# A change to a kernel

A Trainium2 kernel in raw Bass. Each change is traced through the code before it is run; then its result is given, and at the end why.

## The inputs

From the reference program:

~~~python
D_MODEL = 1024
BATCH = 1
SEQ = 512
DEPTH = 2
DEC_BATCH = 8
DEC_SEQ = 4
PAST_LEN = 256
PAGE_SIZE = 128
N_A = DEPTH // 2
N_B = DEPTH - N_A
MEM_LEN = 256
MEM_HEADS = 4
MEM_W = D_MODEL // 4
MEM_HD = MEM_W // MEM_HEADS
C_A = D_MODEL - MEM_W
CONV_A_WIDTH = 31
DIFF_HD = 64
DIFF_VD = 2 * DIFF_HD
DIFF_HEADS = (D_MODEL - MEM_W) // DIFF_VD
DIFF_QW = DIFF_HEADS * 2 * DIFF_HD
DIFF_KVW = DIFF_HEADS * DIFF_VD
FFN_CONV_WIDTH = 3
D_FF = ((8 * D_MODEL // 3 + 255) // 256) * 256
Q_BLOCK = 128
EPS = 1e-6
LN_EPS = 1e-5
NEG_INF = -1e30
kernel_name = 'yoco_conformer_diffattn_memxattn_step'
~~~

The reference program's inputs, by name, type and shape:

~~~text
x_prompt: float32 [1, 512, 1024]
x_sample: float32 [8, 4, 1024]
mem_prompt: float32 [1, 256, 1024]
cache_mem_k: float32 [2, 8, 256, 4, 64]
cache_mem_v: float32 [2, 8, 256, 4, 64]
state_conv_a: float32 [1, 8, 30, 768]
state_ffn_conv: float32 [2, 8, 2, 2816]
cache_k: float32 [20, 128, 6, 128]
cache_v: float32 [20, 128, 6, 128]
page_table: int32 [8, 2]
norm_mix: float32 [2, 1024]
norm_ffn: float32 [2, 1024]
norm_mem: float32 [2, 1024]
w_mem_kv: float32 [2, 1024, 512]
mem_q_norm: float32 [2, 64]
mem_k_norm: float32 [2, 64]
w_in_a: float32 [1, 1024, 1792]
conv_a_w: float32 [1, 31, 768]
conv_a_b: float32 [1, 768]
ln_a_g: float32 [1, 768]
ln_a_b: float32 [1, 768]
w_out_a: float32 [1, 1024, 1024]
norm_kv: float32 [1024]
w_kv: float32 [1024, 1536]
k_norm: float32 [2, 64]
w_in_b: float32 [1, 1024, 1024]
q_norm: float32 [1, 2, 64]
lambdas: float32 [1, 4, 64]
subln_g: float32 [1, 128]
w_out_b: float32 [1, 1024, 1024]
w_up: float32 [2, 1024, 5632]
ffn_conv_w: float32 [2, 3, 2816]
ffn_conv_b: float32 [2, 2816]
w_down: float32 [2, 2816, 1024]
~~~

## The kernel

This version passes the check below. Parts that the changes do not touch are left out, as marked.

~~~python
import math
from contextlib import ExitStack
import concourse.bass as bass
from concourse import mybir
F32 = mybir.dt.float32
F32R = mybir.dt.float32r
I32 = mybir.dt.int32
ALU = mybir.AluOpType
ACT = mybir.ActivationFunctionType
AX = mybir.AxisListType
P = 128
D = 1024
KD = D // P
NPR = 512
DB, DS = 8, 4
NSA = DB * DS
T = NPR + NSA
HT = T // 2
QB = NPR // P
# ... lines 20 to 55 left out
def build(nc, a):
    ctx = ExitStack()
    with ctx:
        def sem(name):
            return ctx.enter_context(nc.semaphore(name))
# ... lines 61 to 172 left out
        ynat, e = place("y_rows_out", [P, 2, QB, P], at=e)
        ysam, _ = place("y_sample_out", [NSA, D], at=e)
        acc = [ctx.enter_context(nc.psum_tensor(f"acc{i}", [P, 2, 512], F32)) for i in range(2)]
        psX = ctx.enter_context(nc.psum_tensor("psX", [P, 2, 512], F32))
        psT = ctx.enter_context(nc.psum_tensor("psT", [P, 2, 512], F32))
        ld_const, ld_rows, ld_state, ld_mem = (sem(n) for n in ("ld_const", "ld_rows", "ld_state", "ld_mem"))
        ld_x = [sem(f"ld_x{i}") for i in range(2)]
        w_loaded = [sem(f"w_loaded{i}") for i in range(4)]
        w_hi_ready, w_lo_ready = sem("w_hi_ready"), sem("w_lo_ready")
        mm_done = sem("mm_done")
        acc_free = sem("acc_free")
        setup_filled, setup_drained = sem("setup_filled"), sem("setup_drained")
        zeroed = sem("zeroed")
        sq_ready, sq_used = sem("sq_ready"), sem("sq_used")
        turned, var_ready, sd_ready = sem("turned"), sem("var_ready"), sem("sd_ready")
        xg_hi, xg_lo, xb_h, xb_l = sem("xg_hi"), sem("xg_lo"), sem("xb_h"), sem("xb_l")
        mg_h, mg_l = sem("mg_h"), sem("mg_l")
        tile_ev, tile_pe, qk_done = sem("tile_ev"), sem("tile_pe"), sem("qk_done")
        sig_ready, conv_step = sem("sig_ready"), sem("conv_step")
        taps_hi, taps_lo, glu_ready, cu_h, cu_l, diag_ready, diag_used, taps_summed = (sem(n) for n in (
            "taps_hi", "taps_lo", "glu_ready", "glu_hi_ready", "glu_lo_ready", "diag_ready", "diag_used", "taps_summed"))
        conv_total = sem("conv_total")
        ln_mean, ln_m, ln_c, ln_n, ln_y, ln_hi = (sem(n) for n in (
            "ln_mean", "ln_m", "ln_c", "ln_n", "ln_y", "ln_hi"))
        cm_hi, cm_lo = sem("cm_hi"), sem("cm_lo")
        ma_S, ma_nb, ma_exp, ma_p, ma_T, ma_aT, ma_pv, ma_o = (sem("ma_" + n) for n in (
            "scores", "max", "exp", "probs", "turned", "copied", "pv", "out"))
        mc_k, mc_v, qm_zero, qm_ready = sem("mc_k"), sem("mc_v"), sem("qm_zero"), sem("qm_ready")
        ms_T, ms_kc, ms_S = sem("ms_turned"), sem("ms_copied"), sem("ms_scores")
        mx_nb, mx_exp, mx_p, mx_T, mx_aT, mx_pv, mx_o = (sem("mx_" + n) for n in (
            "max", "exp", "probs", "turned", "copied", "pv", "out"))
        at_S, at_nb, at_exp, at_p, at_T, at_aT, at_pv, at_O = (sem("at_" + n) for n in (
            "scores", "max", "exp", "probs", "turned", "copied", "pv", "out"))
        kp_ld = [sem(f"kp_ld{i}") for i in range(2)]
        vp_ld = [sem(f"vp_ld{i}") for i in range(2)]
        ld_pt = sem("ld_pt")
        qp_zero, qp_ready, kn_ready = sem("qp_zero"), sem("qp_ready"), sem("kn_ready")
        ds_T, ds_kc, ds_S, ds_nb, ds_exp, ds_p, ds_A, ds_a, ds_pv, ds_row, ds_rc, ds_rT, ds_o = (sem("ds_" + n) for n in (
            "turned", "copied", "scores", "max", "exp", "probs", "folded", "fold_copied", "pv", "rows", "rows_copied",
            "rows_turned", "out"))
        sb_sq, sb_sum, sb_read = sem("sb_squared"), sem("sb_summed"), sem("sb_read")
        kn_T, kn_c = sem("kn_turned"), sem("kn_copied")
        mk_T, mk_c = sem("mk_turned"), sem("mk_copied")
        ct_T, ct_c = sem("ct_turned"), sem("ct_copied")
        conv_ready, gelu_ready, u_ready, uhi_ready, ulo_ready = (sem(n) for n in (
            "gate_conv_ready", "gelu_ready", "u_ready", "uhi_ready", "ulo_ready"))
        ft_T, ft_c = sem("ft_turned"), sem("ft_copied")
        y_T, y_c = sem("y_turned"), sem("y_copied")
        ld_lam, lam_sum, lam_exp = sem("ld_lam"), sem("lam_sum"), sem("lam_exp")
# ... lines 222 to 227 stand in the diff
        blk = cst[:, C_BLK:C_BLK + P]
        col, put, nrow = {}, [], [0]
        def param(name, src, n):
            col[name] = nrow[0]
            done = 0
            while done < n:
                r = nrow[0] + done
                k = min(n - done, P - r % P)
                put.append((r, k, src, done))
                done += k
            nrow[0] += n
        param("norm_mix", a["norm_mix"].rearrange("l (c p) -> (l c) p", p=P), 16)
        param("norm_ffn", a["norm_ffn"].rearrange("l (c p) -> (l c) p", p=P), 16)
        param("norm_mem", a["norm_mem"].rearrange("l (c p) -> (l c) p", p=P), 16)
        param("norm_kv", a["norm_kv"].rearrange("(c p) -> c p", p=P), 8)
        param("conv_a_b", a["conv_a_b"].rearrange("l (c p) -> (l c) p", p=P), CC)
        param("ln_a_g", a["ln_a_g"].rearrange("l (c p) -> (l c) p", p=P), CC)
        param("ln_a_b", a["ln_a_b"].rearrange("l (c p) -> (l c) p", p=P), CC)
        param("conv_a_w", a["conv_a_w"].rearrange("l t (c p) -> (l t c) p", p=P), TAPS * CC)
        param("ffn_conv_w", a["ffn_conv_w"].rearrange("l t (c p) -> (l t c) p", p=P), 2 * FTAPS * FC)
        param("ffn_conv_b", a["ffn_conv_b"].rearrange("l (c p) -> (l c) p", p=P), 2 * FC)
        param("k_norm", a["k_norm"].rearrange("(o c) d -> o (c d)", o=1), 1)
        param("q_norm", a["q_norm"].rearrange("o c d -> o (c d)"), 1)
        param("subln", a["subln_g"], 1)
        param("mem_q", None, 2)
        param("mem_k", None, 2)
        NROW = nrow[0]
        def pcol(name, i=0, rows_=slice(0, P)):
            return pT[rows_, col[name] + i:col[name] + i + 1]
        def pcol_at(name, i):
            return pT[:, bass.ds(i + col[name], 1)]
        SQ = dict(n0=0, mem=8, tA=16, ln=22, n1=28, n2=36, tB=44, n3=58)
        RT = dict(n0=0, mem=1, ln=2, n1=3, n2=4, n3=5)
        PARAMS_AT = KD // 2
        tiles = {}
        for s in [S_MEM - 2, S_MEM - 1] + list(range(S_MEM, S_MEM + 8)) + list(range(S_B, S_B + 20)):
            if s < S_MEM:
                kind = "q"
            elif s < S_MEM + 8:
                kind = "k" if (s - S_MEM) % 4 < 2 else "v"
            else:
                kind = "kvq"[(s - S_B) % 3] if s < S_B + 18 else "q"
            nq = sum(1 for v in tiles.values() if v[0] != "v")
            tiles[s] = (kind, len(tiles), nq if kind != "v" else None)
        def sq_index(s):
            nq = tiles[s][2]
            return SQ["tA"] + nq if s < S_B else SQ["tB"] + nq - 6
# ... lines 275 to 304 left out
        def _(sp):
            sp.dma_start(cst[:, :], a["consts"]).then_inc(ld_const, 16)
            x_rows = a["x_prompt"].rearrange("o (i p) n -> (o p) i n", p=P)
            sp.dma_start(xnat[0:NSA, QB, :], a["x_sample"].rearrange("b t n -> (b t) n")).then_inc(ld_x[0], 16)
            sp.dma_start(xnat[:, 0:QB, 0:512], x_rows[:, :, 0:512]).then_inc(ld_x[0], 16)
            for r, k, src, done in put:
                if src is not None:
                    sp.dma_start(rows[r % P:r % P + k, r // P, :], src[done:done + k, :]).then_inc(ld_rows, 16)
                    continue
            for name in ("mem_q", "mem_k"):
                r = col[name]
                assert r // P == (r + 1) // P
                for h in range(2):
                    sp.dma_start(rows[r % P:r % P + 2, r // P, h * MHD:(h + 1) * MHD],
                                 a[name + "_norm"]).then_inc(ld_rows, 16)
            sp.dma_start(xnat[:, 0:QB, 512:D], x_rows[:, :, 512:D]).then_inc(ld_x[1], 16)
            def load(s, src, kb=KD):
                if not isinstance(s, int) or s >= 4:
                    sp.wait_ge(w_lo_ready, s - 3)
                slot = s % 4 if isinstance(s, int) else slot_of[0]
                sp.dma_start(wraw[:, slot, 0:kb * P].rearrange("p (k n) -> p k n", n=P), src).then_inc(w_loaded[slot], 16)
            slot_of = [0]
            def block_cols(w, m, k0=0, kb=KD):
                return w[k0 * P:(k0 + kb) * P, m * P:(m + 1) * P].rearrange("(k p) n -> p k n", p=P)
            win, wmem = a["w_in_a"][0], a["w_mem_kv"]
            for s in range(S_IN, S_MEM):
                m = s // 2 + CC * (s % 2) if s < 2 * CC else s
                load(s, block_cols(win, m))
                if s == 1:
                    sp.dma_start(crow[0:120, :, :], a["state_conv_a"][0].rearrange("(g b) t n -> (b t) g n", g=2)
                                 ).then_inc(ld_state, 16)
                    sp.dma_start(frow[:, :], a["state_ffn_conv"].rearrange("l b r n -> (l b r) n")).then_inc(ld_state, 16)
                    sp.dma_start(lamin[:, :, :].rearrange("p c n -> p (c n)"),
                                 a["lambdas"].rearrange("o c n -> o (c n)").partition_broadcast(P)).then_inc(ld_lam, 16)
                    sp.dma_start(mnat[:, :, :], a["mem_prompt"].rearrange("o (i p) n -> (o p) i n", p=P)
                                 ).then_inc(ld_mem, 16)
            for s in range(S_MEM, S_OUT[0]):
                l, m = divmod(s - S_MEM, 4)
                load(s, block_cols(wmem[l], m))
            for l in range(2):
                wo = a["w_out_a"][0] if l == 0 else a["w_out_b"][0]
                for m in range(KD):
                    load(S_OUT[l] + m, block_cols(wo, m))
                for g, (g0, n) in enumerate(GROUPS):
                    with sp.Fori(0, n // 2) as i:
                        for c in range(4):
                            s = UP[l][g] + c
                            slot_of[0] = s % 4
                            first = g0 + c // 2 + FC * (c % 2)
                            src = a["w_up"][l][:, bass.ds(i * (2 * P) + first * P, P)].rearrange("(k p) n -> p k n", p=P)
                            load(i * 4 + s, src)
                    with sp.Fori(0, 2) as i:
                        for c in range(4):
                            s = DOWN[l][g] + c
                            slot_of[0] = s % 4
                            src = a["w_down"][l][g0 * P:(g0 + n) * P, bass.ds(i * (4 * P) + c * P, P)
                                                 ].rearrange("(k p) n -> p k n", p=P)
                            load(i * 4 + s, src, kb=n)
                if l == 0:
                    for h in range(H):
                        load(S_B + 3 * h, block_cols(a["w_kv"], h))
                        load(S_B + 3 * h + 1, block_cols(a["w_kv"], H + h))
# ... lines 367 to 372 stand in the diff
                pe.wait_ge(w_lo_ready, s + 1)
                if not isinstance(s, int) or s >= 2:
                    pe.wait_ge(acc_free, s - 1)
                n, parts = (HT, 2) if cols == T else (cols, 1)
                for k in range(kb):
                    if ready:
                        ready(k)
                    wh, wl = whi[:, slot, k * P:(k + 1) * P], wlo[:, slot, k * P:(k + 1) * P]
                    for q, (w, x) in enumerate(((wh, hi), (wh, lo), (wl, hi))):
                        for c in range(parts):
                            last = nc.tensor.matmul(acc[slot][:, c, 0:n], w, x[:, k, c * n:(c + 1) * n],
                                                    start=(k == 0 and q == 0), stop=(k == kb - 1 and q == 2))
                    if k == kb - 1:
                        last.then_inc(mm_done, 1)
                    if hooks:
                        hooks(k)
            def square_sum(k, out, w, cols=T, first=True, final=True):
                pe.wait_ge(sq_ready, k + 1)
                n, parts = (HT, 2) if cols == T else (cols, 1)
                for c in range(parts):
                    last = nc.tensor.matmul(out[:, c, 0:n], w, sqt[:, k % 2, c * n:(c + 1) * n],
                                            start=first, stop=final)
                last.then_inc(sq_used, 1)
            def model_square_sum(norm, out=psX, chunks=KD):
                last = SQ[norm] + chunks - 1
                pe.wait_ge(sq_used, last)
                for c in range(2):
                    nc.tensor.matmul(out[:, c, 0:HT], ones[:, :], total[:, c * HT:(c + 1) * HT], start=True, stop=False)
                square_sum(last, out, ones[:, :], first=False)
            def tile_hook(s):
                kind, t, nq = tiles[s]
                if kind != "v":
                    square_sum(sq_index(s), acc[s % 2], blk, cols_of(s))
                    return
                pe.wait_ge(tile_ev, t + 1)
                src = qf[:, t % 2, :]
                if s < S_B:
                    for i in range(MB):
                        last = nc.tensor.transpose(acc[s % 2][:, 0, i * P:(i + 1) * P], src[:, i * P:(i + 1) * P], ident)
                else:
                    for i in range(QB):
                        nc.tensor.transpose(acc[s % 2][:, 0, i * P:(i + 1) * P], src[:, i * P:(i + 1) * P], ident)
                    last = nc.tensor.transpose(acc[s % 2][0:NSA, 1, 0:P], src[:, NPR:T], ident)
                last.then_inc(tile_pe, 1)
            pe.wait_ge(ld_const, 16)
            pe.wait_ge(zeroed, 1)
            def setup_bank(q):
# ... lines 420 to 516 left out
            for s in range(2, S_MEM):
                mm_step(s, s % 2, xa_hi, xa_lo, hooks=lambda k, s=s: beside(s, k))
            for s in range(S_MEM, S_OUT[0]):
                l = (s - S_MEM) // 4
                mm_step(s, s % 2, mg_hi[l], mg_lo[l], cols=MEM,
                        ready=(lambda k, l=l: pe.wait_ge(mg_l, 8 * l + k + 1)) if (s - S_MEM) % 4 == 0 else None,
                        hooks=lambda k, s=s: beside(s, k))
# ... lines 524 to 574 left out
                pe.wait_ge(acc_free, S_OUT[l])
                for m in range(8):
                    if m < 7:
                        scores(m + 1)
                    turn_cached(m)
                    if m:
                        pv(m - 1)
                        scores_cached(m - 1)
                    turn(m)
                pv(7)
                scores_cached(DB - 1)
                pe.wait_ge(ma_o, base + 8)
            def mem_sample(l):
                pe.wait_ge(mx_p, l + 1)
                for m in range(MB):
                    last = nc.tensor.transpose(psT[:, 0, m * P:(m + 1) * P], et[:, 0, m * P:(m + 1) * P], ident)
                last.then_inc(mx_T, 1)
                pe.wait_ge(mx_aT, l + 1)
                pe.wait_ge(mc_v, 16 * DB * (l + 1))
                for b_ in range(DB):
                    for c in range(MC):
                        for m in range(MB):
                            x = (b_ * MC + c) * 16
                            last = nc.tensor.matmul(psX[:, 1, x:x + 16], mcache[:, b_, m * MW + c * P:m * MW + (c + 1) * P],
                                                    pTt[:, m, b_ * 16:(b_ + 1) * 16], start=(m == 0), stop=(m == MB - 1))
                last.then_inc(mx_pv, 1)
            mem_attention(0, mq)
            pe.wait_ge(conv_total, CC - 1)
            for c in range(2):
                last = nc.tensor.matmul(acc[0][:, c, 0:HT], ones[:, :], total[:, c * HT:(c + 1) * HT], start=True, stop=True)
            last.then_inc(ln_mean, 1)
            mem_sample(0)
            pe.wait_ge(ln_m, 1)
            model_square_sum("ln", acc[0], CC)
            def out_section(l):
                order = [CC, CC + 1] + list(range(CC)) if l == 0 else list(range(KD))
                for m in range(KD):
                    s = S_OUT[l] + m
                    pe.wait_ge(w_lo_ready, s + 1)
                    pe.wait_ge(acc_free, s - 1)
                    for i, k in enumerate(order):
                        if m == 0:
                            pe.wait_ge(cm_lo, 8 * l + i + 1)
                        wh, wl = whi[:, s % 2, k * P:(k + 1) * P], wlo[:, s % 2, k * P:(k + 1) * P]
                        for q, (w, x) in enumerate(((wh, xb_hi), (wh, xb_lo), (wl, xb_hi))):
                            for c in range(2):
                                last = nc.tensor.matmul(acc[s % 2][:, c, 0:HT], w, x[:, k, c * HT:(c + 1) * HT],
# ... lines 622 to 627 stand in the diff
                        mm_step(s0 + c, (s0 + c) % 2, xa_hi, xa_lo,
                                ready=xa_ready(norm) if g == 0 and c == 0 else None,
                                hooks=(lambda k: model_square_sum("n%d" % norm) if k == 3 else None) if g == 0 and c == 0 else None)
                    with pe.Fori(1, n // 2) as i:
                        for c in range(4):
                            mm_step(i * 4 + (s0 + c), (s0 + c) % 2, xa_hi, xa_lo)
                    s0 = DOWN[l][g]
                    if g < 2:
                        for c in range(4):
                            mm_step(s0 + c, (s0 + c) % 2, xb_hi, xb_lo, kb=n,
                                    ready=(lambda k: pe.wait_ge(ulo_ready, l * FC + g0 + k + 1)) if c == 0 else None)
                        with pe.Fori(1, 2) as i:
                            for c in range(4):
                                mm_step(i * 4 + (s0 + c), (s0 + c) % 2, xb_hi, xb_lo, kb=n)
                        continue
# ... lines 643 to 649 stand in the diff
                    return
# ... lines 651 to 663 stand in the diff
                                               gcol[:, 4 * r:4 * r + n // FC, :], ident)
                last.then_inc(ft_T, 1)
# ... lines 666 to 672 stand in the diff
                if what == "S":
                    if i == 0:
                        pe.wait_ge(qk_done, 6 + 2 * h + 2)
                    if n:
                        pe.wait_ge(at_exp, n)
                    else:
                        pe.wait_ge(turned, RT["n2"] + 1)
                    for c in range(2):
                        r = slice(c * MHD, (c + 1) * MHD)
                        last = nc.tensor.matmul(psX[:, c, 0:L], qT[r, h % 2, i * P:(i + 1) * P], kT[r, h, 0:L],
                                                start=True, stop=True)
                    last.then_inc(at_S, 1)
                elif what == "T":
                    pe.wait_ge(at_p, n + 1)
                    if n:
                        pe.wait_ge(at_aT, n)
                    for j in range(i + 1):
                        last = nc.tensor.transpose(psT[:, 0, j * P:(j + 1) * P], prb[:, n % 2, j * P:(j + 1) * P], ident)
                    last.then_inc(at_T, 1)
                else:
                    pe.wait_ge(at_aT, n + 1)
                    if n:
                        pe.wait_ge(at_O, n)
                    if i == 0:
                        pe.wait_ge(acc_free, S_B + 3 * h + 2)
                    for j in range(i + 1):
                        last = nc.tensor.matmul(psT[:, 1, 0:P], vnat[:, h % 2, j, :], pTt[:, j, :],
                                                start=(j == 0), stop=(j == i))
                    last.then_inc(at_pv, 1)
            pe.wait_ge(ft_c, 1)
            for s in range(S_B, S_B + 20):
                def hooks(k, s=s):
                    if k % 2 == 0:
                        for what, n in beat(4 * (s - S_B) + k // 2):
                            attend(what, n)
                    if k == 4 and s > S_B:
                        tile_hook(s - 1)
                    if k == 3 and s == S_B:
                        model_square_sum("n2")
                q_step = (s - S_B) % 3 == 2 or s >= S_B + 18
                hi, lo = (xb_hi, xb_lo) if q_step else (xa_hi, xa_lo)
                ready = xa_ready(2) if s == S_B else (lambda k: pe.wait_ge(xb_l, k + 1)) if s == S_B + 2 else None
                mm_step(s, s % 2, hi, lo, ready=ready, hooks=hooks)
            for b_ in range(80, LAST_BEAT + 1):
                if b_ == 82:
                    tile_hook(S_B + 19)
                for what, n in beat(b_):
# ... lines 720 to 758 left out
                for b2 in range(2):
                    b_ = 2 * g + b2
                    if b2:
                        turn_pages(b_, 1)
                        turn_pages(b_, 2)
                    else:
                        turn_pages(b_ + 1, 0)
                    pe.wait_ge(ds_kc, 3 * b_ + 3)
                    if b2 == 0:
                        pe.wait_ge(qp_ready, g + 1)
                        if g:
                            pe.wait_ge(ds_exp, g)
                    for h in range(H):
                        last = nc.tensor.matmul(psX[:, 0, 0:NKEY], qpad[:, b2, h * P:(h + 1) * P], kTs[:, h, :],
                                                start=(b2 == 0 and h == 0), stop=(b2 == 1 and h == H - 1))
                    last.then_inc(ds_S, 1)
                turn_pages(2 * g + 2, 0)
                turn_pages(2 * g + 2, 1)
                pe.wait_ge(ds_p, g + 1)
                for kb in range(PAGES):
                    nc.tensor.matmul(psX[:, 1, kb * 48:(kb + 1) * 48], exps[:, kb * P:(kb + 1) * P], cs[:, :],
                                     start=True, stop=True)
                last = nc.tensor.matmul(psX[0:NSA, 1, 96:144], exps[:, PAST:NKEY], cs[:, :], start=True, stop=True)
                last.then_inc(ds_A, 1)
                turn_pages(2 * g + 2, 2)
                pe.wait_ge(ds_a, g + 1)
                for b2 in range(2):
                    pe.wait_ge(vp_ld[b2], 32 * (g + 1))
                    for h in range(H):
                        for pg in range(PAGES):
                            last = nc.tensor.matmul(o_rows(h), apad[:, b2, pg, h, :], vpg[:, b2, pg, h * VD:(h + 1) * VD],
                                                    start=(g + b2 + pg == 0 and h % 4 == 0), stop=False)
                last.then_inc(ds_pv, 1)
                for i in SUB_HEADS[g]:
                    output_norm(i)
            for h in range(H):
                last = nc.tensor.matmul(o_rows(h), anew[:, h, :], vnew[:, h, :], start=False, stop=h in (3, H - 1))
            last.then_inc(ds_row, 1)
            pe.wait_ge(ds_rc, 1)
            for h in range(H):
                last = nc.tensor.transpose(psX[:, 1, h * NSA:(h + 1) * NSA], orow[:, h * VD:(h + 1) * VD],
                                           ident[0:NSA, 0:NSA])
            last.then_inc(ds_rT, 1)
            output_norm(H)
            pe.wait_ge(sb_read, H + 1)
            mem_attention(1, mq2)
            mem_sample(1)
# ... lines 806 to 812 stand in the diff
            def split_hi(s, slot=None, loads=None):
                if slot is None:
                    if s >= STEPS:
                        return
                    slot, loads = s % 4, s // 4 + 1
                act.wait_ge(w_loaded[slot], loads * 16)
                if not isinstance(s, int) or s >= 2:
                    act.wait_ge(mm_done, s - 1)
                nc.scalar.activation(whi[:, slot % 2, :], wraw[:, slot, :], ACT.Copy).then_inc(w_hi_ready, 1)
            nsq = [0]
            def square(src, n=T):
                k = nsq[0]
                nsq[0] += 1
                if k >= 2:
                    act.wait_ge(sq_used, k - 1)
                nc.scalar.activation(sqt[:, k % 2, 0:n], src, ACT.Square).then_inc(sq_ready, 1)
            nrt = [0]
            def root(n):
                k = nrt[0]
                nrt[0] += 1
                w = n // 32
                act.wait_ge(var_ready, k + 1)
                nc.scalar.activation(small[:, 1, 0:w], small[:, 0, 0:w], ACT.Sqrt).then_inc(sd_ready, 1)
            def scaled_hi(dst, c, src, gain, s_):
                nc.scalar.activation(dst[:, c, :], src, ACT.Copy, scale=gain).then_inc(s_, 1)
            split_hi(0)
            split_hi(1)
            for c in range(KD):
                act.wait_ge(setup_drained, c + 2 + (c >= PARAMS_AT))
                square(xT[:, c, :])
                for cc in range(0 if c == PARAMS_AT else c, c + 1) if c >= PARAMS_AT else ():
                    scaled_hi(xa_hi, cc, xT[:, cc, :], pcol("norm_mix", cc), xg_hi)
            root(T)
            act.wait_ge(lam_sum, 1)
            nc.scalar.activation(lamt[:, 2:4], lamt[:, 0:2], ACT.Exp).then_inc(lam_exp, 1)
            def tile_sq(s):
                kind, t, nq = tiles[s]
                if kind != "v":
                    act.wait_ge(tile_ev, t + 1)
                    square(qf[:, t % 2, 0:cols_of(s)], cols_of(s))
            def tile_end(s):
                kind, t, nq = tiles[s]
                if kind != "v":
                    root(cols_of(s))
                    return
                act.wait_ge(tile_pe, sum(1 for v in tiles.values() if v[0] == "v" and v[1] <= t))
                if s < S_B:
# ... lines 860 to 914 left out
            def memory_keys_out(l):
                act.wait_ge(mk_T, l + 1)
                if l:
                    act.wait_ge(st_mk, 16)
# ... lines 919 to 979 left out
                for c in range(MC):
                    nc.scalar.activation(xb_hi[:, CC + c, :], tile_[:, c, :], ACT.Copy).then_inc(cm_hi, 1)
            mem_attention(0)
            mem_sample(0)
            for j in range(CC):
                act.wait_ge(ln_c, j + 1)
                square(convt[:, j, :])
            mix_hi(0, mT)
            root(T)
            for j in range(CC):
                act.wait_ge(ln_n, j + 1)
                if j >= 1:
                    act.wait_ge(cm_lo, MC + j)
                nc.scalar.activation(qf[:, 1, :], convt[:, j, :], ACT.Silu, bias=pcol("ln_a_b", j),
                                     scale=pcol("ln_a_g", j)).then_inc(ln_y, 1)
                act.wait_ge(ln_y, j + 1)
                nc.scalar.activation(xb_hi[:, j, :], qf[:, 1, :], ACT.Copy).then_inc(cm_hi, 1)
            def out_section(l, gain):
                for m in range(KD):
                    s = S_OUT[l] + m
                    split_hi(s + 2)
                    act.wait_ge(acc_free, s + 1)
                    square(xT[:, m, :])
                    scaled_hi(xa_hi, m, xT[:, m, :], pcol(gain, 8 * l + m), xg_hi)
                root(T)
            def ffn(l):
                for g, (g0, n) in enumerate(GROUPS):
                    def up(i, s0=UP[l][g]):
                        for cc in range(2):
                            q = i * 2 + (l * FC + g0 + cc)
                            s = s0 + 2 * cc
                            split_hi(i * 4 + (s + 2), (s + 2) % 4, i + ((s + 2) // 4 + 1))
                            act.wait_ge(conv_ready, q + 1)
                            nc.scalar.activation(gel[:, :], gcv[:, :], ACT.Gelu_apprx_tanh,
                                                 bias=pcol_at("ffn_conv_b", q)).then_inc(gelu_ready, 1)
                            split_hi(i * 4 + (s + 3), (s + 3) % 4, i + ((s + 3) // 4 + 1))
                            act.wait_ge(u_ready, q + 1)
                            nc.scalar.activation(xb_hi[:, bass.ds(i * 2 + cc, 1), :].rearrange("p o n -> p (o n)"),
                                                 prod[:, :], ACT.Copy).then_inc(uhi_ready, 1)
                    with act.Fori(0, n // 2) as i:
                        up(i)
                    s0 = DOWN[l][g]
                    if g < 2:
                        with act.Fori(0, 2) as i:
                            for c in range(4):
                                s = s0 + c + 2
                                split_hi(i * 4 + s, s % 4, i + (s // 4 + 1))
                        continue
                    for m in range(KD):
                        s = s0 + m
                        split_hi(s + 2)
                        if l == 0:
# ... lines 1032 to 1043 stand in the diff
                if m >= 2:
                    act.wait_ge(st_y[m % 2], 16 * (m // 2))
                nc.scalar.activation(ynat[:, m % 2, :, :].rearrange("p i n -> p (i n)"), psT[:, m % 2, :], ACT.Copy
                                     ).then_inc(y_c, 1)
                if m == KD - 1:
                    for g in range(2):
                        nc.scalar.activation(ysam[:, g * 512:(g + 1) * 512], psX[0:NSA, g, :], ACT.Copy).then_inc(y_c, 1)
            def ffn_tail(l):
                act.wait_ge(ft_T, l + 1)
                if l:
                    act.wait_ge(st_ft, 32)
                nc.scalar.activation(fout[0:4 * FC, 0:4, :].rearrange("p i n -> p (i n)"), psT[0:4 * FC, 0, :],
                                     ACT.Copy).then_inc(act_self, 1)
                nc.scalar.activation(fout[0:2 * FC, 4, :], psT[0:2 * FC, 1, 0:P], ACT.Copy).then_inc(ft_c, 1)
                own[0] += 1
            act.wait_ge(st_cs, 32)
            act.wait_ge(st_mk, 32)
            out_section(0, "norm_ffn")
            ffn(0)
            act.wait_ge(st_ft, 32)
            act.wait_ge(mm_done, S_B)
            for c in range(KD):
                scaled_hi(xb_hi, c, xT[:, c, :], pcol("norm_mix", 8 + c), xb_h)
            def attend(what, n):
                i = n % QB
                L = (i + 1) * P
                if what == "S":
                    act.wait_ge(at_nb, n + 1)
                    for c in range(2):
                        last = nc.scalar.activation(et[:, c, 0:L], psX[:, c, 0:L], ACT.Exp, bias=stat[:, n % 2, 2 + c:3 + c],
                                                    scale=ISQ, accum_out=stat[:, n % 2, 4 + c:5 + c])
                    last.then_inc(at_exp, 1)
                elif what == "T":
                    act.wait_ge(at_T, n + 1)
                    if n:
                        act.wait_ge(at_pv, n)
                    nc.scalar.activation(pTt[:, 0:i + 1, :].rearrange("p i n -> p (i n)"), psT[:, 0, 0:L], ACT.Copy
                                         ).then_inc(at_aT, 1)
            def react(b):
                for what, n in beat(b):
                    attend(what, n)
            for s in range(S_B, S_B + 20):
                b0 = 4 * (s + 1 - S_B)
                tile_sq(s)
                react(b0)
                split_hi(s + 2)
                react(b0 + 1)
# ... lines 1091 to 1144 left out
        def _(dve):
# ... lines 1146 to 1276 left out
            def tile_norm(s):
# ... lines 1278 to 1286 left out
                elif s < S_OUT[0]:
                    l, c = divmod(s - S_MEM, 4)
                    out, gain = memk[:, l, c, :], pcol("mem_k", l)
                elif s < S_B + 18:
# ... lines 1291 to 1565 left out
            dve.wait_ge(st_ft, 32)
# ... lines 1567 to 1576 left out
            def attend(what, n):
# ... lines 1578 to 1587 left out
                elif what == "N":
# ... lines 1589 to 1597 left out
                elif what == "O":
# ... lines 1599 to 1701 left out
        def _(pool):
# ... lines 1703 to 1705 left out
            pool.dma_start(a["s_conv_a"][0][:, 0:TAPS - 1 - DS, :], a["state_conv_a"][0][:, DS:, :]).then_inc(st_misc, 16)
# ... lines 1707 to 1731 left out
            def memory_values_out(l):
                pool.wait_ge(acc_free, S_MEM + 4 * l + 4)
                pool.dma_start(a["p_mem_v"][l][0].rearrange("(m p) h d -> p m (h d)", p=P), memv[:, l, :, :]).then_inc(st_mv, 16)
            def memory_keys_out(l):
                pool.wait_ge(mk_c, l + 1)
                pool.dma_start(a["p_mem_k"][l][0].rearrange("(m p) h d -> p m (h d)", p=P), mkn[:, :, :]).then_inc(st_mk, 16)
# ... lines 1738 to 1746 left out
                                        ).then_inc(conv_total, 1)
            memory_values_out(1)
            memory_keys_out(1)
            mem_cache_v(0)
            pool.wait_ge(ln_mean, 1)
            add_squares("ln", CC)
            pool.wait_ge(ct_c, 3)
            pool.dma_start(a["p_conv_a"][0][0], ctail[0:TAPS - 1, 0, :]).then_inc(st_cs, 16)
            pool.dma_start(a["s_conv_a"][0][:, TAPS - 1 - DS:, :], ctail[:, 1, :]).then_inc(st_cs, 16)
            add_squares("n1")
            def ffn_tail(l):
                pool.wait_ge(ft_c, l + 1)
                pool.dma_start(a["s_ffn_conv"][l].rearrange("b r (j n) -> (b r j) n", n=P).rearrange("(g p) n -> p g n", g=4),
                               fout[0:4 * FC, 0:4, :]).then_inc(st_ft, 16)
                pool.dma_start(a["p_ffn_conv"][l][0].rearrange("r (j n) -> (r j) n", n=P), fout[0:2 * FC, 4, :]).then_inc(st_ft, 16)
            add_squares("n2")
            ffn_tail(0)
            for h in range(H):
                pool.wait_ge(acc_free, S_B + 3 * h + 2)
                pool.dma_start(a["p_v"][0].rearrange("(i p) h d -> p i h d", p=P)[:, :, h, :], vnat[:, h % 2, :, :]
                               ).then_inc(st_v[h % 2], 16)
            pool.dma_start(a["s_v"].rearrange("b t h d -> (b t) (h d)"), vnew[:, :, :].rearrange("p h d -> p (h d)")
                           ).then_inc(st_misc, 16)
            pool.wait_ge(mm_done, S_B + 20)
            pool.memset(qpad[:, :, :], 0.0).then_inc(qp_zero, 1)
            pool.memset(qm[:, :, :], 0.0).then_inc(qm_zero, 1)
            pool.wait_ge(ld_pt, 16)
            def pages(dst, cache, b_, done):
                for pg in range(PAGES):
                    page = pool.value_load(ptab[0:1, b_ * PAGES + pg:b_ * PAGES + pg + 1], min_val=0,
                                           max_val=a[cache].shape[0] - 1)
                    pool.dma_start(dst[:, b_ % 2, pg, :],
                                   a[cache][bass.ds(page, 1)].rearrange("o p h d -> (o p) (h d)")).then_inc(done[b_ % 2], 16)
            for b_ in range(2):
                pages(kpg, "cache_k", b_, kp_ld)
                pages(vpg, "cache_v", b_, vp_ld)
            pool.wait_ge(kn_c, H + 1)
            pool.dma_start(a["p_k"][0].rearrange("(i p) h d -> p i (h d)", p=P), knat[:, :, :]).then_inc(st_kn, 16)
            pool.dma_start(a["s_k"].rearrange("b t h d -> (b t) (h d)"), knsam[:, :]).then_inc(st_kn, 16)
            for b_ in range(2, DB):
                pool.wait_ge(ds_T, 3 * (b_ - 2) + 3)
                pages(kpg, "cache_k", b_, kp_ld)
                if b_ == 2:
                    pool.wait_ge(st_kn, 32)
                    mem_cache_k(1)
                if b_ % 2:
                    pool.wait_ge(ds_pv, b_ // 2)
                    for b2 in (b_ - 1, b_):
# ... lines 1795 to 1808 stand in the diff
    "y_prompt": (1, NPR, D), "y_sample": (DB, DS, D), "p_mem_k": (2, 1, MEM, MH, MHD), "p_mem_v": (2, 1, MEM, MH, MHD),
    "p_conv_a": (1, 1, TAPS - 1, CA), "p_ffn_conv": (2, 1, FTAPS - 1, FF), "p_k": (1, NPR, H, VD), "p_v": (1, NPR, H, VD),
    "s_conv_a": (1, DB, TAPS - 1, CA), "s_ffn_conv": (2, DB, FTAPS - 1, FF), "s_k": (DB, DS, H, VD), "s_v": (DB, DS, H, VD),
}
def constants():
    import numpy as np
    c = np.zeros((P, C_ALL), np.float32)
    r = np.arange(P)
    c[:, C_ID:C_ID + P] = r[:, None] == r[None, :]
    c[:, C_BLK:C_BLK + P] = r[:, None] // MHD == r[None, :] // MHD
    c[:, C_MASK:C_MASK + P] = np.where(r[None, :] <= r[:, None], 0.0, -1e30)
    for g in range(DB // 2):
        for row in range(P):
            j = row % 64
            if j < 48:
                b_, t = 2 * g + j // DS % 2, j % DS
                for col in range(NSA):
                    if col // DS != b_ or col % DS > t:
                        c[row, C_NEW + g * NSA + col] = -1e30
    for j in range(48):
        c[j, C_FOLD + j] = c[64 + j, C_FOLD + j] = 1.0
    return c
def kernel(**inputs):
    import numpy as np
    import concourse.bacc as bacc
    from concourse.bass_utils import run_bass_kernel_spmd
    nc = bacc.Bacc("TRN2", target_bir_lowering=False, num_devices=1)
    arrays, aps = {}, {}
    for name, x in list(inputs.items()) + [("consts", constants())]:
        x = np.ascontiguousarray(x)
        arrays[f"in_{name}"] = x
        aps[name] = nc.dram_tensor(f"in_{name}", x.shape, mybir.dt.from_np(x.dtype), kind="ExternalInput").ap()
    for name, shape in _OUTS.items():
        aps[name] = nc.dram_tensor(f"out_{name}", shape, F32, kind="ExternalOutput").ap()
    build(nc, aps)
    r = run_bass_kernel_spmd(nc, [arrays], core_ids=[0])
    return tuple(r.results[0][f"out_{name}"] for name in _OUTS)
~~~

## The check

Each version is built for the chip and then run in the instruction-level simulator with its race detector on. The run must end, and the outputs must be finite and agree with the reference within bounds. A version can fail by a data race, a semaphore race, a deadlock, NaN or inf, wrong values, a read of memory that it has not written, or a refusal by the build. The simulator fills memory that was never written with NaN and refuses most reads of bytes that still belong to an earlier tile.

## Change 1, to the kernel above

~~~diff
--- before.py
+++ after.py
@@ -222,6 +222,7 @@
         dve_self, act_self = sem("dve_self"), sem("act_self")
         st_mk, st_mv, st_misc, st_kn, st_ft, st_cs = (sem(n) for n in (
             "st_mk", "st_mv", "st_misc", "st_kn", "st_ft", "st_cs"))
+        st_ys = sem("st_ys")
         st_y = [sem(f"st_y{i}") for i in range(2)]
         st_v = [sem(f"st_v{i}") for i in range(2)]
         ident = cst[:, C_ID:C_ID + P]
@@ -367,6 +368,12 @@
                         load(S_B + 3 * h + 2, block_cols(a["w_in_b"][0], h))
                     for c in range(MC):
                         load(S_B + 18 + c, block_cols(a["w_in_b"][0], H + c))
+            for m in range(KD - 2, KD):
+                sp.wait_ge(y_c, m + 1)
+                sp.dma_start(a["y_prompt"][0].rearrange("(i p) n -> p i n", p=P)[:, :, m * P:(m + 1) * P],
+                             ynat[:, m % 2, :, :]).then_inc(st_y[m % 2], 16)
+            sp.wait_ge(y_c, KD + 2)
+            sp.dma_start(a["y_sample"].rearrange("b t n -> (b t) n"), ysam[:, :]).then_inc(st_ys, 16)
         @block.tensor
         def _(pe):
             def mm_step(s, slot, hi, lo, kb=KD, cols=T, ready=None, hooks=None):
@@ -622,6 +629,11 @@
                                                         start=(i == 0 and q == 0), stop=(i == KD - 1 and q == 2))
                     last.then_inc(mm_done, 1)
             def ffn(l, norm):
+                def beside_down(m, k):
+                    if (m, k) == (1, 1):
+                        ffn_tail(l)
+                    if k == 3 and m:
+                        after_chunk(l, m - 1)
                 for g, (g0, n) in enumerate(GROUPS):
                     s0 = UP[l][g]
                     for c in range(4):
@@ -643,7 +655,7 @@
                     for m in range(KD):
                         mm_step(s0 + m, (s0 + m) % 2, xb_hi, xb_lo, kb=n,
                                 ready=(lambda k: pe.wait_ge(ulo_ready, l * FC + g0 + k + 1)) if m == 0 else None,
-                                hooks=lambda k, m=m: after_chunk(l, m - 1) if k == 3 and m else None)
+                                hooks=lambda k, m=m: beside_down(m, k))
                     after_chunk(l, KD - 1)
             def after_chunk(l, m):
                 if l == 0:
@@ -651,13 +663,13 @@
                 pe.wait_ge(acc_free, DOWN[1][2] + m + 1)
                 if m >= 2:
                     pe.wait_ge(y_c, m - 1)
+                else:
+                    pe.wait_ge(ft_c, 2)
                 for i in range(QB):
                     nc.tensor.transpose(psT[:, m % 2, i * P:(i + 1) * P], xT[:, m, i * P:(i + 1) * P], ident)
                 last = nc.tensor.transpose(psX[0:NSA, m // 4, (m % 4) * P:(m % 4 + 1) * P], xT[:, m, NPR:T], ident)
                 last.then_inc(y_T, 1)
             def ffn_tail(l):
-                if l:
-                    pe.wait_ge(y_c, KD)
                 for r in range(5):
                     n = 4 * FC if r < 4 else 2 * FC
                     last = nc.tensor.transpose(psT[0:n, r // 4, (r % 4) * P:(r % 4 + 1) * P],
@@ -666,7 +678,6 @@
             pe.wait_ge(turned, RT["ln"] + 1)
             out_section(0)
             ffn(0, 1)
-            ffn_tail(0)
             def attend(what, n):
                 h, i = divmod(n, QB)
                 L = (i + 1) * P
@@ -806,7 +817,6 @@
             pe.wait_ge(mx_o, 2)
             out_section(1)
             ffn(1, 3)
-            ffn_tail(1)
         @block.scalar
         def _(act):
             own = [0]
@@ -1032,12 +1042,13 @@
                             act.wait_ge(acc_free, s + 1)
                             square(xT[:, m, :])
                             scaled_hi(xa_hi, m, xT[:, m, :], pcol("norm_kv", m), xg_hi)
-                        elif m >= 1:
+                        if m == 1:
+                            ffn_tail(l)
+                        if l and m >= 1:
                             y_rows(m - 1)
                     if l:
                         y_rows(KD - 1)
-                    ffn_tail(l)
-                    if l == 0:
+                    else:
                         root(T)
             def y_rows(m):
                 act.wait_ge(y_T, m + 1)
@@ -1795,14 +1806,12 @@
                         pages(vpg, "cache_v", b2, vp_ld)
             mem_cache_v(1)
             add_squares("n3")
-            for m in range(KD):
+            ffn_tail(1)
+            for m in range(KD - 2):
                 pool.wait_ge(y_c, m + 1)
                 pool.dma_start(a["y_prompt"][0].rearrange("(i p) n -> p i n", p=P)[:, :, m * P:(m + 1) * P],
                                ynat[:, m % 2, :, :]).then_inc(st_y[m % 2], 16)
-            pool.wait_ge(y_c, KD + 2)
-            pool.dma_start(a["y_sample"].rearrange("b t n -> (b t) n"), ysam[:, :]).then_inc(st_misc, 16)
-            ffn_tail(1)
-            for s_, n in ((st_mk, 32), (st_mv, 32), (st_misc, 48), (st_y[0], 8 * KD), (st_y[1], 8 * KD), (st_kn, 32), (st_ft, 64),
+            for s_, n in ((st_mk, 32), (st_mv, 32), (st_misc, 32), (st_ys, 16), (st_y[0], 8 * KD), (st_y[1], 8 * KD), (st_kn, 32), (st_ft, 64),
                           (st_cs, 32), (st_v[0], 48), (st_v[1], 48)):
                 pool.wait_ge(s_, n)
 _OUTS = {
~~~

### Trace

1. The diff, hunk by hunk.
 - A new semaphore `st_ys` is declared.
 - The sync queue gains the y_prompt stores for m = 6, 7 (reading `ynat` slots 0 and 1, incrementing `st_y`) and the y_sample store (reading `ysam`, incrementing `st_ys`), behind `y_c` waits.
 - On PE, `beside_down(m, k)` calls `ffn_tail(l)` at (1, 1) and `after_chunk(l, m - 1)` at k == 3. The last down group uses it as its hook.
 - `after_chunk` for m < 2 gains `pe.wait_ge(ft_c, 2)`. `ffn_tail` loses its wait `y_c >= KD`. The trailing `ffn_tail(0)` and `ffn_tail(1)` calls go. The buffers are `psT` banks 0 and 1, and `psX`.
 - ACT runs `ffn_tail(l)` at m == 1 of the last down loop, after `split_hi(s + 2)` and before `y_rows(0)`. `root(T)` moves to an else branch.
 - Pool runs `ffn_tail(1)` before the y stores, keeps stores 0 to 5, and changes its final waits.

2. Stores moved to sync. Do the totals hold? `st_y[0]` gets m = 0, 2, 4 from pool and 6 from sync, which is 4 * 16 = 64 = 8 * KD, and `st_y[1]` gets the same. `st_misc` drops from 48 to 32 because the y_sample increment left it, and `st_ys` gets 16. ACT waits `st_y[m % 2] >= 16 * (m // 2)` before refilling a slot. For m = 6 that is 48, all from pool stores 0, 2, 4. Store 6 is issued only after `y_c >= 7`, which follows that wait, so store 6 cannot help to meet it. For `ysam`, `y_c >= KD + 2` = 10 covers eight row copies and two sample copies. These counts close.

3. Weight loads on sync. Do the new waits stand in front of any load? They follow the whole `for l in range(2)` loop, so every weight load has been issued already. The operands are DRAM and SBUF, legal for a DMA.

4. PE `ffn_tail(0)` at (1, 1). Is `gcol` complete? Step m = 0 of the last group waits `ulo_ready` up to the last chunk of the layer, and `ffn_tail` comes after that in PE program order. The DVE lines that write `gcol` are left out, so their order against `ulo_ready` cannot be read. `psT` has no other PE writer in this phase for l = 0, since `after_chunk(0, ...)` returns at once. No hang for l = 0: PE increments `ft_T` at k == 1 and waits for no `ft_c` in the loop. ACT takes `ft_T >= 1` during its m = 1 trip, and PE's `pe.wait_ge(ft_c, 1)` comes later.

5. Sizes for l = 1. D_FF is ((2730 + 255) // 256) * 256 = 2816, so FC = 22. The `GROUPS` line is left out, but `if g < 2` with a tail group gives three groups. The weight slots hold at most KD = 8 blocks, as `whi[:, slot, k * P:...]` and the default `kb=KD` loads show. With two groups of at most 8, the last has n >= 22 - 16 = 6. Hence its `mm_step` runs k = 0..5 at least, and `last.then_inc(mm_done, 1)` fires at k == kb - 1 >= 5.

6. PE queue for l = 1, with s0 = DOWN[1][2]. Step m = 0 (step s0) completes with `mm_done` = s0 + 1, since each step adds one. Step m = 1 is s0 + 1:
 - k = 0: matmuls.
 - k = 1: matmuls, then the hook issues `ffn_tail(1)`, five transposes into `psT`, and `ft_T` becomes 2.
 - k = 2: matmuls.
 - k = 3: matmuls, then the hook calls `after_chunk(1, 0)`. It waits `acc_free >= s0 + 1`, which the draining of step s0 can meet. Being m = 0, it then takes the else branch, `pe.wait_ge(ft_c, 2)`.
 - k = 4, 5: stand behind that wait, with the matmul that raises `mm_done` to s0 + 2.

7. Who raises `ft_c` to 2? The printed increment is the second activation in ACT's `ffn_tail`, one per layer. Layer 0 gives 1, so layer 1's call must run. It sits in the m = 1 trip of ACT's loop, whose lines in order are `s = s0 + m`, `split_hi(s + 2)`, the l == 0 block (skipped), and `if m == 1: ffn_tail(l)`.

8. ACT queue for l = 1.
 - m = 0: `split_hi(s0 + 2)` waits `mm_done >= s0 + 1`, met by step s0. Neither tail nor y_rows runs.
 - m = 1: `split_hi(s0 + 3)`. Does it return early? Only if s0 + 3 >= STEPS, but steps s0 to s0 + 7 still exist, so it does not. It runs `act.wait_ge(mm_done, s - 1)` with s = s0 + 3, that is `mm_done >= s0 + 2`. This is the completion of step s0 + 1, the very step PE is inside.

9. Can anything break the cycle? ACT stands at `mm_done >= s0 + 2` with `ffn_tail(1)` behind it in its own instruction stream. PE stands at `ft_c >= 2` with the k = 4, 5 matmuls of step s0 + 1 behind it. The Trainium skill says matmuls start and complete in program order and that only LDWEIGHTS is pulled ahead, so the later matmul cannot pass the wait. DVE needs step s0 + 1 finished before draining it, and pool waits `ft_c >= 2` in its own `ffn_tail(1)`. Sync waits `y_c >= 7`. None of these raises `mm_done` or `ft_c`.

10. Did the earlier order have this cycle? There, `after_chunk(1, 0)` for m < 2 waited only for `acc_free`. The first `y_c` wait is for chunk 2, at step m = 3, needing `y_c >= 1` from ACT's m = 1 trip. That trip needs only step s0 + 1 finished. The margin was two steps, and the new wait asks for a result within the same step.

11. The remaining place, `root(T)` in the else branch, still runs only for l == 0 after the loop. It follows the layer's squares and takes `var_ready` as before. No fault there.

12. Weighing: the stores and semaphore totals close, and layer 0's tail has no cycle. In layer 1 the wait of PE for `ft_c` 2 inside down step 1 and the wait of ACT for that step's `mm_done` before its tail form a cycle that no timing avoids. The forecast is a hang in the last down group of layer 1, before any y row is written.

Verdict before the run: it deadlocks (chance of passing: 2 in 100).

### Result

The version deadlocked.

~~~text
DeadlockException: Deadlock detected!
simulate(): machine quiescent with 52 timeline(s) still parked — deadlock:
  core 0 I-12075: parked on SemWait { wait: SyncWait { sync_type: semaphore, id: 112, ant_name: Some("mm_done"), wait_mode: sem_ge_imm, wait_value: Some(188), wait_reg: None }, receive_overhead_ns: 8 }
  core 0 I-15862: parked on SemWait { wait: SyncWait { sync_type: semaphore, id: 112, ant_name: Some("mm_done"), wait_mode: sem_ge_imm, wait_value: Some(188), wait_reg: None }, receive_overhead_ns: 7 }
[cut]
~~~

## Trying a fix

Steps 6 to 9 of the trace found this cycle. The cut message shows two waits for `mm_done` 188, which fits s0 + 2, with `ft_c` 2 missing behind ACT's wait. ACT's tail must precede `split_hi(s + 2)` at m == 1; PE's buffer guard must stay.

~~~diff
--- before.py
+++ after.py
@@ -1038,4 +1038,6 @@
                     for m in range(KD):
                         s = s0 + m
+                        if m == 1:
+                            ffn_tail(l)
                         split_hi(s + 2)
                         if l == 0:
@@ -1043,6 +1045,4 @@
                             square(xT[:, m, :])
                             scaled_hi(xa_hi, m, xT[:, m, :], pcol("norm_kv", m), xg_hi)
-                        if m == 1:
-                            ffn_tail(l)
                         if l and m >= 1:
                             y_rows(m - 1)
~~~

ACT now needs only `ft_T`, which PE raises at k == 1 of step s0 + 1; that step's high weights were issued at m == -1, in the previous group's loop. `ft_c` then releases PE before ACT asks for `mm_done` s0 + 2. Counts are unchanged. The remaining risks rest on left-out lines: `gcol` may not be finished that early, or `fout` may share bytes with buffers still live. Both seem less likely than a pass. Chance of passing: 80 in 100.

The patched version stopped with an error in the simulator.

~~~text
RuntimeError: Attempt to update semaphore #231 st_y0 but it's being used by a software dma
~~~

### A second try, on top of the first

The deadlock is gone, and a second fault that it hid now shows, so the first cause and patch were right as far as they went. The message names `st_y0`, that is `st_y[0]`, as a semaphore in use by a software DMA when another kind of update reaches it. Pool's `dma_start` for m = 0, 2, 4 is a software DMA and increments it. Change 1 moved m = 6 to `sp.dma_start`, a hardware-generated DMA, but kept `.then_inc(st_y[m % 2], 16)`. `st_y[1]` has the same slip at m = 7. Trace step 2 counted only totals. The repair needs one kind of issuer per semaphore. `st_ys` is incremented only from sync, and nothing waits for it before the end, so it can take all three sync stores: 3 * 16 = 48. Each `st_y` then ends at 3 * 16 = 48, which is 8 * (KD - 2).

~~~diff
--- before.py
+++ after.py
@@ -372,5 +372,5 @@
                 sp.wait_ge(y_c, m + 1)
                 sp.dma_start(a["y_prompt"][0].rearrange("(i p) n -> p i n", p=P)[:, :, m * P:(m + 1) * P],
-                             ynat[:, m % 2, :, :]).then_inc(st_y[m % 2], 16)
+                             ynat[:, m % 2, :, :]).then_inc(st_ys, 16)
             sp.wait_ge(y_c, KD + 2)
             sp.dma_start(a["y_sample"].rearrange("b t n -> (b t) n"), ysam[:, :]).then_inc(st_ys, 16)
@@ -1812,5 +1812,5 @@
                 pool.dma_start(a["y_prompt"][0].rearrange("(i p) n -> p i n", p=P)[:, :, m * P:(m + 1) * P],
                                ynat[:, m % 2, :, :]).then_inc(st_y[m % 2], 16)
-            for s_, n in ((st_mk, 32), (st_mv, 32), (st_misc, 32), (st_ys, 16), (st_y[0], 8 * KD), (st_y[1], 8 * KD), (st_kn, 32), (st_ft, 64),
+            for s_, n in ((st_mk, 32), (st_mv, 32), (st_misc, 32), (st_ys, 48), (st_y[0], 8 * (KD - 2)), (st_y[1], 8 * (KD - 2)), (st_kn, 32), (st_ft, 64),
                           (st_cs, 32), (st_v[0], 48), (st_v[1], 48)):
                 pool.wait_ge(s_, n)
~~~

Pool alone now raises `st_y`, and sync alone raises `st_ys`. ACT's largest wait is 16 * 3 = 48 on each `st_y`, met by pool's three stores per slot. The final waits equal the totals, and 48 on `st_ys` needs all three sync stores complete. No semaphore is added. The remaining risk is the values, or a race through left-out buffer placements; the run got as far as the y stores without such a report, which makes it small. Chance of passing: 91 in 100.

The patched version passed the check.

The run confirms that the message about `st_y0` is gone and that the version ends with agreeing values; it was not run on a chip. Together the patches cure both faults. ACT's split for step s0 + 3 now stands behind the tail. The first forecast's "in the previous group's loop" is false: the split for step s0 + 1 is issued in the up loop of the same group.

## Why change 1 failed

The rule for the cycle comes from the code: each queue's wait stood ahead of the increment that the other needed. Before the change, chunk 0 waited for no result of ACT's m = 1 trip, which protected these lines. The first try's "ACT now needs only `ft_T`" leaves out that the layer 1 tail also waits for `st_ft` 32, which ACT has already waited for after `ffn(0)`. A chip would hang too, since the Trainium skill's page on debugging hangs lists unsatisfiable semaphore waits as a cause. Not run on a chip.

The second fault has its own rule, which comes from the simulator's refusal: a semaphore that a software DMA is using takes no increments from another kind of issuer. DMAs issued from Pool are software-generated and those from sync hardware-generated. Before the change pool alone raised each `st_y`. The Trainium skill's page on DMA advises dedicating one semaphore, and it shows that the two kinds reach 16 differently. The runs do not show what a chip does when they share one.

The trace in hindsight. The forecast of a hang was right, and steps 6 to 9 decided it. It was not the whole story: once the cycle was gone, the simulator refused the shared `st_y`. The totals in step 2 hold, but the step did not ask which kind of DMA raises each semaphore, and step 12 weighed the stores as sound on those totals.

Step 5 rested on the left-out `GROUPS` line, step 8 on the unseen value of `STEPS`, and step 9's words on DVE on left-out code. Step 9's "Sync waits `y_c >= 7`" overlooks the last weight load, for step s0 + 7, which waits for `w_lo_ready` s0 + 4. That count needs the low weights of step s0 + 3, whose high weights ACT has not yet split. Sync therefore most likely stands at that load, ahead of its `y_c` wait; the DVE lines that raise `w_lo_ready` are left out. The cycle between PE and ACT is the same either way. Step 4 left the order of the `gcol` writes open; the patched version keeps that PE placement and passed the simulator.

To carry over. When a wait is added to a queue, find the instruction that raises it and check that nothing ahead of that instruction on its queue waits, directly or through other queues, for work that stands behind the new wait. Inside a matmul step's hook before the last k, that work includes the completion of the same step. An interleaved helper must be placed on both queues with this in mind. When a DMA moves to another queue, check also which kind of DMA raises its semaphore, since matching totals do not make the sharing allowed.
